# A change to a kernel

A Trainium2 kernel in raw Bass. Each change is traced through the code before it is run; then its result is given, and at the end why.

## The inputs

From the reference program:

~~~python
D_MODEL = 1024
BATCH = 1
SEQ = 256
DEPTH = 4
DEC_BATCH = 8
DEC_SEQ = 1
PAST_LEN = 256
PAGE_SIZE = 128
N_MIXERS = 3
N_RET_LAYERS = (DEPTH + 2) // 3
N_POOL_LAYERS = (DEPTH + 1) // 3
N_ATT_LAYERS = DEPTH // 3
RET_HEADS = 4
RET_DK = D_MODEL // RET_HEADS
RET_DV = 2 * D_MODEL // RET_HEADS
RET_CHUNK = 128
RET_IN = 2 * RET_HEADS * RET_DK + 2 * RET_HEADS * RET_DV
POOL_WINDOWS = (2, 4, 8, 16)
POOL_GROUPS = len(POOL_WINDOWS)
POOL_GW = D_MODEL // POOL_GROUPS
POOL_PREV = max(POOL_WINDOWS) - 1
ATT_GROUPS = ((128, 1), (512, 4), (2048, 16))
ATT_HEADS = 16
ATT_DH = D_MODEL // ATT_HEADS
ATT_IN = len(ATT_GROUPS) * 3 * ATT_HEADS * ATT_DH
FFN_HIDDEN = ((8 * D_MODEL + 3 * 256 - 1) // (3 * 256)) * 256
NORM_EPS = 1e-6
GN_EPS = 1e-5
NEG_INF = -1e30
kernel_name = 'hybrid_retention_pool_dilated_decoder_step'
_drawn_inputs = setup_inputs
def setup_inputs(seed: int = 0) -> dict:
    key = jax.random.key(seed)
    ks = jax.random.split(key, 16)
    d = D_MODEL
    def nrm(k, shape, scale=1.0):
        return jax.random.normal(k, shape, jnp.float32) * scale
    wb = [min(w, PAST_LEN) for (w, _) in ATT_GROUPS]
    return {
        'x_prompt': nrm(ks[0], (BATCH, SEQ, d)),
        'x_sample': nrm(ks[1], (DEC_BATCH, DEC_SEQ, d)),
        'state_ret': nrm(ks[2], (N_RET_LAYERS, DEC_BATCH, RET_HEADS, RET_DK, RET_DV)),
        'state_pool': nrm(ks[3], (N_POOL_LAYERS, DEC_BATCH, POOL_PREV, d)),
        'cache_kv_g0': nrm(ks[4], (N_ATT_LAYERS, DEC_BATCH, wb[0], 2, ATT_HEADS, ATT_DH)),
        'cache_kv_g1': nrm(ks[5], (N_ATT_LAYERS, DEC_BATCH, wb[1], 2, ATT_HEADS, ATT_DH)),
        'cache_kv_g2': nrm(ks[6], (N_ATT_LAYERS, DEC_BATCH, wb[2], 2, ATT_HEADS, ATT_DH)),
        'norm_gains': 1.0 + nrm(ks[7], (DEPTH, 4, d), 0.05),
        'w_in_ret': nrm(ks[8], (N_RET_LAYERS, d, RET_IN), d ** -0.5),
        'w_out_ret': nrm(ks[9], (N_RET_LAYERS, RET_HEADS * RET_DV, d), (RET_HEADS * RET_DV) ** -0.5),
        'w_grp_pool': nrm(ks[10], (N_POOL_LAYERS, POOL_GROUPS, POOL_GW, POOL_GW), POOL_GW ** -0.5),
        'scale_pool': 1.0 + nrm(ks[11], (N_POOL_LAYERS, d), 0.1),
        'w_in_attn': nrm(ks[12], (N_ATT_LAYERS, d, ATT_IN), d ** -0.5),
        'w_out_attn': nrm(ks[13], (N_ATT_LAYERS, d, d), d ** -0.5),
        'w_ffn_in': nrm(ks[14], (DEPTH, d, 2 * FFN_HIDDEN), d ** -0.5),
        'w_ffn_out': nrm(ks[15], (DEPTH, FFN_HIDDEN, d), FFN_HIDDEN ** -0.5),
    }
def setup_inputs(seed=0):
    import zlib
    import numpy as np
    out = dict(_drawn_inputs(seed))
    spreads = {}
    factors = {}
    for name, (base, spread) in spreads.items():
        noise = np.random.default_rng([zlib.crc32(name.encode()), seed]).standard_normal(out[name].shape)
        drawn = base * np.exp(spread * noise) if base else spread * noise
        out[name] = __import__('jax').numpy.asarray(drawn.astype(out[name].dtype))
    for name, factor in factors.items():
        out[name] = (out[name] * factor).astype(out[name].dtype)
    return out
~~~

## The kernel

This version passes the check below. Parts that the changes do not touch are left out, as marked.

~~~python
from contextlib import ExitStack
import numpy as np
import concourse.bass as bass
from concourse import mybir
F32 = mybir.dt.float32
F32R = mybir.dt.float32r
ALU = mybir.AluOpType
ACT = mybir.ActivationFunctionType
AX = mybir.AxisListType
P = 128
D = 1024
SEQ = 256
DECB = 8
T = SEQ + DECB
KD = D // P
# ... lines 16 to 18 left out
RH, RDK, RDV = 4, 256, 512
AH, ADH = 16, 64
# ... lines 21 to 25 left out
UC = 256
# ... lines 27 to 34 left out
def shape_tables():
# ... lines 36 to 56 left out
    att = np.zeros((P, ATT_TAB), np.float32)
    at = 0
    for c in range(2):
        for g, (w, dil) in enumerate(GROUPS):
# ... lines 61 to 65 left out
            at += (c + 1) * P
    for h in range(AH):
        att[:, at + h] = -s[0, h] * (P - n)
    b_new = np.full((P, AH), -1e30)
# ... lines 70 to 80 stand in the diff
     y_prompt, y_sample, ret_p, ret_s, pool_p, pool_s, kv0_p, kv0_s, kv1_p, kv1_s, kv2_p, kv2_s) = io
    caches, kv_p, kv_s = (cache0, cache1, cache2), (kv0_p, kv1_p, kv2_p), (kv0_s, kv1_s, kv2_s)
# ... lines 83 to 85 left out
    where = {}
    for sub in range(N_SUB):
# ... lines 88 to 124 left out
    for sub in range(N_SUB):
        end = where[sub + 1, "in"] if sub + 1 < N_SUB else NU
        whole = sub % 2 == 0 and sub // 2 % 3 == 0
        after = sub % 2 == 1 and sub // 2 % 3 == 0
# ... lines 129 to 131 left out
    pair_at = {}
    npair = 0
    for sub in range(N_SUB):
# ... lines 135 to 148 left out
    with ctx:
        def sb(name, shape, dt=F32, stack=ctx):
            return stack.enter_context(nc.sbuf_tensor(name, shape, dt))
        def sem(name):
            return ctx.enter_context(nc.semaphore(name))
        acc = ctx.enter_context(nc.psum_tensor("acc", [P, 4, 512], F32))
        mix = ctx.enter_context(nc.psum_tensor("mix", [P, 4, 512], F32))
# ... lines 156 to 160 left out
        sq = sb("sq", [P, KD, T])
        g_hi = sb("g_hi", [P, KD, T], F32R)
        g_lo = sb("g_lo", [P, KD, T], F32R)
# ... lines 164 to 166 left out
        rstd_post = sb("rstd_post", [P, T])
        rstd_pre = sb("rstd_pre", [P, T])
        ident, ones = tbase[:, 0:P], tbase[:, P:2 * P]
# ... lines 170 to 205 left out
        with ExitStack() as s:
            tatt = sb("tatt", [P, ATT_TAB], F32, s)
            aq = sb("aq", [P, 2, 3, 2, T], F32, s)
# ... lines 209 to 225 stand in the diff
        DT = tret[:, 0:RH * P].rearrange("p (h n) -> p h n", h=RH)
        XI = tret[:, RH * P:2 * RH * P].rearrange("p (h n) -> p h n", h=RH)
# ... lines 228 to 230 left out
        gT = sq[:, :, :].rearrange("p (r v) t -> p r v t", r=2)
        gstd, k_row = std, rstd_post[0:DECB, 0:RDK]
# ... lines 233 to 239 stand in the diff
        hi_split, lo_by_dve, lo_by_pool = sem("hi_split"), sem("lo_by_dve"), sem("lo_by_pool")
        unit_done, acc_read = sem("unit_done"), sem("acc_read")
# ... lines 242 to 244 left out
        ao_hi_ready, ao_lo_ready = sem("ao_hi_ready"), sem("ao_lo_ready")
# ... lines 246 to 269 left out
        prev_turned, prevT_ready, xn_ready, xn_turned, pout_ready, pool_stored = (
            sem("prev_turned"), sem("prevT_ready"), sem("xn_ready"), sem("xn_turned"), sem("pout_ready"),
# ... lines 272 to 278 stand in the diff
        srow_stored = [sem(f"srow_stored{i}") for i in range(2)]
# ... lines 280 to 285 stand in the diff
                        sem("dpv_read"))
# ... lines 287 to 298 left out
        def _(act):
            A = nc.scalar.activation
            def hi(u):
                if u >= NU:
                    return
                act.wait_ge(raw_landed[u % RAW], 16 * (u // RAW + 1))
                if u >= SPL:
                    act.wait_ge(unit_done, u - SPL + 1)
                A(w_hi[:, u % SPL, 0:size[u]], raw[:, u % RAW, 0:size[u]], ACT.Copy).then_inc(hi_split, 1)
            def pre_norm(sub):
                kind = 0 if sub % 2 == 0 else 2
# ... lines 310 to 463 left out
            def pool_mixer(sub):
                u0 = where[sub, "out"]
# ... lines 466 to 476 left out
                act.dma_start(pool_s[0, :, PREV - 1, :], pout[0:DECB, 1, :]).then_inc(pool_stored, 16)
                for g in range(4):
                    act.wait_ge(z_ready, g + 1)
                    A(g_hi[:, 2 * g:2 * g + 2, :], zf[:, g % 2], ACT.Copy).then_inc(z_hi_ready, 1)
                for p in range(4):
                    hi(u0 + p + 2)
                    post_square(sub, p)
# ... lines 484 to 503 stand in the diff
                    par = quad % 2
                    act.wait_ge(row_turned, n + 1)
                    dst = avrow[:, par, g] if kv else akrow
                    if kv == 0 and krows[0]:
                        act.wait_ge(kv_stored, 16 * krows[0])
                    if quad >= 2 and n % 6 == 0:
                        act.wait_ge(row_stored[par], 16 * 3 * (quad // 2))
                    if quad and n % 6 == 0:
                        act.wait_ge(srow_stored[1 - par], 16 * 6 * ((quad + 1) // 2))
                        act.wait_ge(new_in[1 - par], 16 * 6 * ((quad + 1) // 2))
                    A(dst, mix[:, 2, :].rearrange("p (c k) -> p c k", c=2), ACT.Copy)
                    A(srow[:, g, kv, :], mix[0:DECB, 3, 0:UC], ACT.Copy).then_inc(row_evac, 1)
                    act.wait_ge(row_evac, n + 1)
                    cols = slice(quad * UC, (quad + 1) * UC)
                    out = kv_p[g][0, 0].rearrange("w t h e -> w t (h e)")[:, kv, cols]
                    if g == 0:
                        src = dst[:, 1, :]
                    else:
                        out, src = out.rearrange("(c p) n -> p c n", p=P), dst
                    act.dma_start(out, src).then_inc(row_stored[par] if kv else kv_stored, 16)
                    if kv == 0:
                        krows[0] += 1
                    sout = kv_s[g][0, :, 0].rearrange("b t h e -> b t (h e)")[:, kv, cols]
                    act.dma_start(sout, srow[:, g, kv, :]).then_inc(srow_stored[par], 16)
                def exps(i):
# ... lines 529 to 583 stand in the diff
                for par in range(2):
                    act.wait_ge(row_stored[par], 16 * 6)
                    act.wait_ge(srow_stored[par], 16 * 12)
# ... lines 587 to 597 left out
            for j in range(6):
                act.wait_ge(fin_turned, j + 1)
                half = slice((j % 2) * 512, (j % 2) * 512 + 512)
                if j < 4:
                    A(rows_out[:, j // 2, half], mix[:, j, :], ACT.Copy).then_inc(fin_ready, 1)
# ... lines 603 to 609 left out
        def _(dve):
            TT, TS, STT = nc.vector.tensor_tensor, nc.vector.tensor_scalar, nc.vector.scalar_tensor_tensor
# ... lines 612 to 616 left out
            def link(ins):
                dve.wait_ge(dve_step, mark(ins))
            def wide(ap, n):
                return ap.unsqueeze(1).broadcast_to([ap.shape[0], n, ap.shape[-1]])
            def lo(u):
                if u >= NU or on_pool[u]:
                    return
                dve.wait_ge(hi_split, u + 1)
                TT(w_lo[:, u % SPL, 0:size[u]], raw[:, u % RAW, 0:size[u]],
                   w_hi[:, u % SPL, 0:size[u]].bitcast(F32), ALU.subtract).then_inc(lo_by_dve, 1)
            def pair_bank(pair):
                return acc[:, 2 * (pair % 2):2 * (pair % 2) + 2, 0:T]
# ... lines 629 to 792 left out
            def pool_mixer(sub):
# ... lines 794 to 805 left out
                for g, w in enumerate(WINDOWS):
                    pair = xn[:, 2 * g:2 * g + 2, :]
                    link(nc.vector.tensor_copy(pad[:, 0, :, 16:], pair[:, :, 0:SEQ]))
                    for lev in range(g + 1):
                        sh, src, dst = 2 ** lev, pad[:, lev % 2], pad[:, 1 - lev % 2, :, 16:]
                        if lev == g:
                            dst = wsum[:, :, 0:SEQ]
# ... lines 813 to 819 left out
                    TT(zf[:, g % 2], wsum[:], pair, ALU.subtract).then_inc(z_ready, 1)
                for p in range(4):
# ... lines 822 to 828 stand in the diff
                    a = 64 * (hh % 2)
# ... lines 830 to 911 stand in the diff
            for sub in range(N_SUB):
# ... lines 913 to 923 left out
        def _(pool):
            TT = nc.gpsimd.tensor_tensor
            def lo(u):
                if u >= NU or not on_pool[u]:
                    return
                pool.wait_ge(hi_split, u + 1)
                TT(w_lo[:, u % SPL, 0:size[u]], raw[:, u % RAW, 0:size[u]],
                   w_hi[:, u % SPL, 0:size[u]].bitcast(F32), ALU.subtract).then_inc(lo_by_pool, 1)
            def ret_mixer(sub):
                r = ret_subs.index(sub)
                u0 = where[sub, "in"]
# ... lines 935 to 952 left out
            def ffn(sub):
                lay = sub // 2
                u0 = where[sub, "in"]
                for j in range(KF // 2):
                    lo(u0 + 2 * j + 2)
                    pool.wait_ge(h_hi_ready, (KF // 2) * lay + j + 1)
                    TT(h_lo[:, 2 * j:2 * j + 2, :], hid[:, j % 2], h_hi[:, 2 * j:2 * j + 2, :].bitcast(F32),
                       ALU.subtract).then_inc(h_lo_ready, 1)
# ... lines 961 to 964 left out
            for sub in range(N_SUB):
                if sub % 2:
                    ffn(sub)
                elif sub == POOL_SUB:
                    pool.wait_ge(unit_done, where[sub, "in"])
                    nc.gpsimd.memset(pad[:], 0.0).then_inc(pad_zeroed, 1)
                    for g in range(4):
                        pool.wait_ge(z_hi_ready, g + 1)
                        TT(g_lo[:, 2 * g:2 * g + 2, :], zf[:, g % 2], g_hi[:, 2 * g:2 * g + 2, :].bitcast(F32),
                           ALU.subtract).then_inc(z_lo_ready, 1)
                    for p in range(4):
                        lo(where[sub, "out"] + p + 2)
# ... lines 977 to 984 stand in the diff
                    for p in range(4):
                        lo(where[sub, "out"] + p + 2)
# ... lines 987 to 989 left out
        def _(pe):
            MM, TR = nc.tensor.matmul, nc.tensor.transpose
            def proj(u, pair, x_hi, x_lo, ks, first=True, last=True, ready=None, at=0,
                     done=True, between=()):
                between = dict(enumerate(between))
# ... lines 995 to 998 left out
                if first and pair >= 2:
                    pe.wait_ge(acc_read, pair - 1)
# ... lines 1001 to 1020 left out
            def g_ready(sub):
                def wait(k):
                    pe.wait_ge(g_lo_ready, gbase(sub) + k + 1)
                return wait
# ... lines 1025 to 1030 left out
            def pre_stat(sub):
                column_sums([(sq[:, 0, :], (pre_summed, sub + 1)), (sq[:, 1, :], None)], stat)
# ... lines 1033 to 1064 left out
                def query(n):
                    g, b = 32 * r + n, n % 8
                    pe.wait_ge(st_updated, g + 1)
                    for vt in range(4):
                        for kt in range(2):
                            ins = MM(mix[:, 0, vt * 8 + b:vt * 8 + b + 1],
                                     st_out[:, g % 2, kt, vt * P:(vt + 1) * P],
                                     rq[:, (n // 8) % 2, kt, SEQ + b:SEQ + b + 1], start=(kt == 0), stop=(kt == 1))
                    ins.then_inc(qs_done, 1)
# ... lines 1074 to 1177 left out
            def ffn(sub):
                lay = sub // 2
                u0, uo = where[sub, "in"], where[sub, "out"]
                p0, po = pair_at[sub, "in"], pair_at[sub, "out"]
# ... lines 1182 to 1190 left out
            def pool_mixer(sub):
# ... lines 1192 to 1200 left out
                for bank in range(4):
                    for k in range(4):
                        a, b = (SEQ - PREV, SEQ) if bank < 2 else (SEQ, T)
                        ins = TR(mix[0:b - a, bank, k * P:(k + 1) * P], xn[:, 4 * (bank % 2) + k, a:b], ident)
                    ins.then_inc(xn_turned, 1)
                for g in range(4):
                    pe.wait_ge(z_lo_ready, g + 1)
# ... lines 1208 to 1222 stand in the diff
                        ins = TR(mix[0:DECB, 3, t * P:(t + 1) * P], src[:, t, SEQ:T], ident)
                    ins.then_inc(row_turned, 1)
                    turned[0] += 1
                def values(i):
                    quad, hh, c = i // 8, i % 8 // 2, i % 2
                    pe.wait_ge(pt_ready, i + 1)
                    if i:
                        pe.wait_ge(pv_read, i)
                    pe.wait_ge(row_evac, 6 * (quad + 1))
                    t = hh // 2
                    blocks = [(g, kb) for g in range(3) for kb in range(c + 1)]
                    for n, (g, kb) in enumerate(blocks):
                        ins = MM(mix[:, 1, 2 * P:3 * P], avrow[:, quad % 2, g, kb, t * P:(t + 1) * P],
                                 pT[:, n * P:(n + 1) * P], start=(n == 0), stop=(n == len(blocks) - 1))
                    ins.then_inc(pv_done, 1)
                def turn_probs(i):
                    n = 3 * (i % 2 + 1)
                    pe.wait_ge(p_ready, i + 1)
                    if i:
                        pe.wait_ge(pt_ready, i)
# ... lines 1243 to 1327 stand in the diff
                elif sub == POOL_SUB:
                    pool_mixer(sub)
                elif sub == ATT_SUB:
# ... lines 1331 to 1364 left out
~~~

## The check

Each version is built for the chip and then run in the instruction-level simulator with its race detector on. The run must end, and the outputs must be finite and agree with the reference within bounds. A version can fail by a data race, a semaphore race, a deadlock, NaN or inf, wrong values, a read of memory that it has not written, or a refusal by the build. The simulator fills memory that was never written with NaN and refuses most reads of bytes that still belong to an earlier tile.

## Change 1, to the kernel above

~~~diff
--- before.py
+++ after.py
@@ -70,11 +70,16 @@
     for h in range(AH):
         b_new[0:64, h] = -s[1, h] * 4.0 * (64 - n[0:64])
         b_new[64:80, h] = -s[2, h] * 16.0 * (16 - n[0:16])
-        b_new[96:99, h] = 0.0
+        b_new[list(NEW_ROW), h] = 0.0
     att[:, at + AH:at + 2 * AH] = b_new
+    at += 2 * AH
+    for b in range(DECB):
+        for j, g in enumerate((1, 1, 1, 1, 2, 2, 0, 1)):
+            att[[DECB * g + b, 32 + DECB * g + b], at + 8 * b + j] = 1.0
     return base, ret, pool, att
 RET_TAB = 2 * RH * P + RH + DECB
-ATT_TAB = 3 * P + 6 * P + 2 * AH
+NEW_ROW = (96, 112, 80)
+ATT_TAB = 3 * P + 6 * P + 2 * AH + 8 * DECB
 def trunk(nc, io):
     (x_prompt, x_sample, state_ret, state_pool, cache0, cache1, cache2, gains_d, w_in_ret, w_out_ret,
      w_grp, scale_pool, w_in_attn, w_out_attn, w_ffn_in, w_ffn_out, t_base, t_ret, t_pool, t_att,
@@ -209,17 +214,13 @@
             ak = sb("ak", [P, 2, 3, 2, T], F32, s)
             avrow = sb("avrow", [P, 2, 3, 2, UC], F32, s)
             srow = sb("srow", [DECB, 3, 2, UC], F32, s)
-            sc = sb("sc", [P, 2, 6 * P], F32, s)
+            sc0 = sb("sc0", [P, 3 * P], F32, s)
+            sc1 = sb("sc1", [P, 6 * P], F32, s)
             pT = sb("pT", [P, 6 * P], F32, s)
-            nmax = sb("nmax", [P, 2], F32, s)
-            lsum = sb("lsum", [P, 2], F32, s)
-            rl = sb("rl", [P, 2], F32, s)
             kc = sb("kc", [P, DECB, 2, UC], F32, s)
             vc = sb("vc", [P, DECB, 2, UC], F32, s)
-            dS = sb("dS", [P, 2, DECB, 4], F32, s)
-            dP = sb("dP", [32, 227], F32, s)
-            dPT = sb("dPT", [P, 2, 32], F32, s)
-            dst = sb("dst", [32, 4], F32, s)
+            qs = sb("qs", [P, UC], F32R, s)
+            qsel = sb("qsel", [P, 2, P], F32R, s)
         with ExitStack() as s:
             rows_out = sb("rows_out", [P, 2, D], F32, s)
             srows_out = sb("srows_out", [DECB, D], F32, s)
@@ -233,7 +234,19 @@
         av = sq[:, 0:2, :]
         akrow = sq[:, 4:6, 0:UC]
         dprod = sq[:, 2:4, 0:UC]
+        dP, dst = sq[0:32, 6, 0:UC], sq[0:32, 7, 2 * P:2 * P + 4]
+        dS = sq[:, 7, 0:64].rearrange("p (x b h) -> p x b h", x=2, b=DECB)
+        dPT = sq[:, 7, 64:128].rearrange("p (x n) -> p x n", x=2)
+        nmax, lsum, rl = rstd_post[:, 0:2], rstd_post[:, 2:4], rstd_post[:, 4:6]
+        qstage = sq[:, 7, 132:180].rearrange("p (t r) -> p t r", t=2)
+        sc = (sc0, sc1)
         TB = (tatt[:, 0:3 * P], tatt[:, 3 * P:9 * P])
+        def round_at(n):
+            m = n - 8
+            return 8 * (m // 9) + m % 9 if m >= 0 and m % 9 < 8 else None
+        def scores_in(i):
+            wide_bank = mix[:, 2:4, :] if i <= 24 else acc[:, 2 * (i % 2):2 * (i % 2) + 2, :]
+            return wide_bank.rearrange("p b n -> p (b n)")
         dbias = tatt[:, 9 * P:9 * P + 2 * AH].rearrange("p (x h) -> p x h", x=2)
         in_x, in_tab = sem("in_x"), sem("in_tab")
         raw_landed = [sem(f"raw_landed{i}") for i in range(RAW)]
@@ -272,7 +285,7 @@
             sem("pool_stored"))
         z_ready, z_hi_ready, z_lo_ready, pad_zeroed = (
             sem("z_ready"), sem("z_hi_ready"), sem("z_lo_ready"), sem("pad_zeroed"))
-        tab_att, cache_zeroed, cache_in = sem("tab_att"), sem("cache_zeroed"), sem("cache_in")
+        tab_att, cache_zeroed, kc_in, vc_in = sem("tab_att"), sem("cache_zeroed"), sem("kc_in"), sem("vc_in")
         row_turned, row_evac, kv_stored = sem("row_turned"), sem("row_evac"), sem("kv_stored")
         new_in = [sem(f"new_in{i}") for i in range(2)]
         row_stored = [sem(f"row_stored{i}") for i in range(2)]
@@ -280,6 +293,8 @@
         sc_done, sc_biased, max_ready, p_exp, rl_ready, p_ready = (
             sem("sc_done"), sem("sc_biased"), sem("max_ready"), sem("p_exp"), sem("rl_ready"), sem("p_ready"))
         pt_done, pt_ready, pv_done, pv_read = sem("pt_done"), sem("pt_ready"), sem("pv_done"), sem("pv_read")
+        qr_turned, qs_hi, qs_ready, qsel_ready = sem("qr_turned"), sem("qs_hi"), sem("qs_ready"), sem("qsel_ready")
+        q_staged = sem("q_staged")
         qb_done, qb_read, ds_ready, ds_turned, dmax_ready, dp_exp, dp_ready, dpt_done, dpt_ready, dpv_done, \
             dpv_read = (sem("qb_done"), sem("qb_read"), sem("ds_ready"), sem("ds_turned"), sem("dmax_ready"),
                         sem("dp_exp"), sem("dp_ready"), sem("dpt_done"), sem("dpt_ready"), sem("dpv_done"),
@@ -484,20 +499,20 @@
                 act.wait_ge(pool_stored, 48)
                 post_std(sub)
             def att_mixer(sub):
-                u0, p0 = where[sub, "in"], pair_at[sub, "in"]
-                act.wait_ge(cache_zeroed, 1)
+                u0, p0, uo = where[sub, "in"], pair_at[sub, "in"], where[sub, "out"]
+                act.wait_ge(cache_zeroed, 2)
                 act.dma_start(tatt[:], t_att).then_inc(tab_att, 16)
-                def caches_in(quad):
-                    for kv, buf in ((0, kc), (1, vc)):
-                        cols = slice(quad * UC, (quad + 1) * UC)
-                        def view(c):
-                            return c[0].rearrange("b w t h e -> w b t (h e)")[:, :, kv, cols]
-                        act.dma_start(buf[:, :, 0, :], view(cache0)).then_inc(cache_in, 16)
-                        v1 = cache1[0].rearrange("b (w s) t h e -> w b s t (h e)", s=4)[:, :, 0, kv, cols]
-                        act.dma_start(buf[0:64, :, 1, :], v1).then_inc(cache_in, 16)
-                        v2 = cache2[0].rearrange("b (w s) t h e -> w b s t (h e)", s=16)[:, :, 0, kv, cols]
-                        act.dma_start(buf[64:80, :, 1, :], v2).then_inc(cache_in, 16)
-                caches_in(0)
+                def cache_part(quad, kv):
+                    buf, landed = ((kc, kc_in), (vc, vc_in))[kv]
+                    cols = slice(quad * UC, (quad + 1) * UC)
+                    v0 = cache0[0].rearrange("b w t h e -> w b t (h e)")[:, :, kv, cols]
+                    act.dma_start(buf[:, :, 0, :], v0).then_inc(landed, 16)
+                    v1 = cache1[0].rearrange("b (w s) t h e -> w b s t (h e)", s=4)[:, :, 0, kv, cols]
+                    act.dma_start(buf[0:64, :, 1, :], v1).then_inc(landed, 16)
+                    v2 = cache2[0].rearrange("b (w s) t h e -> w b s t (h e)", s=16)[:, :, 0, kv, cols]
+                    act.dma_start(buf[64:80, :, 1, :], v2).then_inc(landed, 16)
+                cache_part(0, 0)
+                cache_part(0, 1)
                 krows = [0]
                 def row_out(n):
                     quad, g, kv = n // 6, n // 2 % 3, n % 2
@@ -529,55 +544,77 @@
                     c = i % 2
                     n = 3 * P * (c + 1)
                     act.wait_ge(max_ready, i + 1)
-                    A(sc[:, i % 2, 0:n], sc[:, i % 2, 0:n], ACT.Exp, bias=nmax[:, i % 2:i % 2 + 1],
+                    A(sc[i % 2][:, 0:n], sc[i % 2][:, 0:n], ACT.Exp, bias=nmax[:, i % 2:i % 2 + 1],
                       accum_out=lsum[:, i % 2:i % 2 + 1]).then_inc(p_exp, 1)
                     act.wait_ge(rl_ready, i + 1)
-                    A(sc[:, i % 2, 0:n], sc[:, i % 2, 0:n], ACT.Copy, scale=rl[:, i % 2:i % 2 + 1])\
+                    A(sc[i % 2][:, 0:n], sc[i % 2][:, 0:n], ACT.Copy, scale=rl[:, i % 2:i % 2 + 1])\
                         .then_inc(p_ready, 1)
                 def turned_out(i):
                     n = 3 * P * (i % 2 + 1)
                     act.wait_ge(pt_done, i + 1)
                     A(pT[:, 0:n], mix[:, 0:2, :].rearrange("p b n -> p (b n)")[:, 0:n], ACT.Copy)\
                         .then_inc(pt_ready, 1)
-                def decode(quad):
-                    act.wait_ge(dmax_ready, quad + 1)
-                    A(dP[:], mix[0:32, 2, 0:227], ACT.Exp, bias=dst[:, 0:1], accum_out=dst[:, 1:2])\
-                        .then_inc(dp_exp, 1)
+                def decode(quad, s):
+                    if s == 0:
+                        act.wait_ge(qr_turned, quad + 1)
+                        A(qs[0:3 * DECB, :], mix[0:3 * DECB, 2, 0:UC], ACT.Copy).then_inc(qs_hi, 1)
+                    if s <= 3:
+                        act.wait_ge(tab_att, 16)
+                        if quad or s:
+                            act.wait_ge(qb_done, 8 * quad + 2 * s)
+                        at = 9 * P + 2 * AH + 16 * s
+                        A(qsel[:].rearrange("p b (j r) -> p (b j) r", j=8),
+                          tatt[:, at:at + 16].unsqueeze(2).broadcast_to([P, 16, 16]), ACT.Copy).then_inc(qsel_ready, 1)
+                    if s == 5:
+                        act.wait_ge(dmax_ready, quad + 1)
+                        A(dP, mix[0:32, 2, 0:2 * P], ACT.Exp, bias=dst[:, 0:1], accum_out=dst[:, 1:2])\
+                            .then_inc(dp_exp, 1)
+                        if quad < 3:
+                            act.wait_ge(qb_read, 8 * quad + 8)
+                            cache_part(quad + 1, 0)
                 def new_rows(quad):
                     act.wait_ge(row_evac, 6 * (quad + 1))
+                    if quad:
+                        act.wait_ge(dpv_read, 2 * quad)
+                        cache_part(quad, 1)
                     for g in range(3):
                         for kv, buf in ((0, kc), (1, vc)):
-                            act.dma_start(buf[96 + g:97 + g, :, 1, :], srow[:, g, kv, :])\
+                            act.dma_start(buf[NEW_ROW[g]:NEW_ROW[g] + 1, :, 1, :], srow[:, g, kv, :])\
                                 .then_inc(new_in[quad % 2], 16)
-                for quad in range(5):
-                    for s in range(9):
-                        if quad == 4 and s > 8:
-                            break
-                        n = 9 * quad + s
-                        if quad < 4:
-                            hi(u0 + n + 2)
-                        prev_slot = n - 1
-                        if 0 <= prev_slot < 36 and prev_slot % 3:
-                            row_out(2 * (prev_slot // 3) + prev_slot % 3 - 1)
-                        if quad and s == 0:
-                            new_rows(quad - 1)
-                        if quad:
-                            if 1 <= s:
-                                turned_out(8 * (quad - 1) + s - 1)
-                            if s < 8:
-                                exps(8 * (quad - 1) + s)
-                            else:
-                                decode(quad - 1)
-                                if quad < 4:
-                                    act.wait_ge(dpv_read, quad)
-                                    caches_in(quad)
+                def ao_hi(k):
+                    A(g_hi[:, k, :], y[:, k, :], ACT.Copy).then_inc(ao_hi_ready, 1)
+                for n in range(36):
+                    quad, s = n // 9, n % 9
+                    hi(u0 + n + 2)
+                    if quad:
+                        decode(quad - 1, s)
+                    if n and (n - 1) % 3:
+                        row_out(2 * ((n - 1) // 3) + (n - 1) % 3 - 1)
+                    if quad and s == 0:
+                        new_rows(quad - 1)
+                    if round_at(n - 1) is not None:
+                        turned_out(round_at(n - 1))
+                    if round_at(n) is not None:
+                        exps(round_at(n))
+                row_out(23)
+                new_rows(3)
+                decode(3, 0)
+                for i in range(24, 32):
+                    if i < 31:
+                        exps(i + 1)
+                    turned_out(i)
+                    if i == 24:
+                        act.wait_ge(unit_done, u0 + 36)
+                        act.wait_ge(pv_read, 24)
+                        act.wait_ge(dpv_read, 6)
+                    if i < 30:
+                        ao_hi(i - 24)
+                    decode(3, i - 23)
                 act.wait_ge(kv_stored, 16 * 12)
-                for k in range(KD):
-                    if k == 0:
-                        act.wait_ge(pv_read, 32)
-                        act.wait_ge(dpv_read, 4)
-                    A(g_hi[:, k, :], y[:, k, :], ACT.Copy).then_inc(ao_hi_ready, 1)
-                uo = where[sub, "out"]
+                act.wait_ge(pv_read, 32)
+                act.wait_ge(dpv_read, 8)
+                for k in (6, 7):
+                    ao_hi(k)
                 for p in range(4):
                     hi(uo + p + 2)
                     post_square(sub, p)
@@ -822,7 +859,7 @@
                     lo(u0 + p + 2)
                     post_evac(sub, p, u0 + p)
             def att_mixer(sub):
-                u0, p0 = where[sub, "in"], pair_at[sub, "in"]
+                u0, p0, uo = where[sub, "in"], pair_at[sub, "in"], where[sub, "out"]
                 s_first = slopes()[0]
                 def pv_evac(i):
                     quad, hh, c = i // 8, i % 8 // 2, i % 2
@@ -830,82 +867,101 @@
                     dve.wait_ge(pv_done, i + 1)
                     nc.vector.tensor_copy(y[a:a + 64, 2 * quad + hh // 2, c * P:(c + 1) * P],
                                           mix[a:a + 64, 1, 2 * P:3 * P]).then_inc(pv_read, 1)
-                def scores(i):
+                def biased(i):
                     quad, hh, c = i // 8, i % 8 // 2, i % 2
                     n = 3 * P * (c + 1)
                     if i == 0:
                         dve.wait_ge(tab_att, 16)
                     dve.wait_ge(sc_done, i + 1)
-                    STT(sc[:, i % 2, 0:n], TB[c], -float(s_first[4 * quad + hh]),
-                        mix[:, 2:4, :].rearrange("p b n -> p (b n)")[:, 0:n], ALU.mult, ALU.add)\
-                        .then_inc(sc_biased, 1)
+                    STT(sc[i % 2][:, 0:n], TB[c], -float(s_first[4 * quad + hh]), scores_in(i)[:, 0:n],
+                        ALU.mult, ALU.add).then_inc(sc_biased, 1)
                     dve.wait_ge(sc_biased, i + 1)
-                    nc.vector.tensor_reduce(nmax[:, i % 2:i % 2 + 1], sc[:, i % 2, 0:n], AX.X, ALU.max,
+                    nc.vector.tensor_reduce(nmax[:, i % 2:i % 2 + 1], sc[i % 2][:, 0:n], AX.X, ALU.max,
                                             negate=True).then_inc(max_ready, 1)
+                def inverse(i):
                     dve.wait_ge(p_exp, i + 1)
                     nc.vector.reciprocal(rl[:, i % 2:i % 2 + 1], lsum[:, i % 2:i % 2 + 1]).then_inc(rl_ready, 1)
-                def decode(q):
-                    dve.wait_ge(cache_in, 16 * 6 * (q + 1))
-                    dve.wait_ge(new_in[q % 2], 16 * 6 * (q // 2 + 1))
-                    for b in range(DECB):
-                        dve.wait_ge(qb_done, 8 * q + b + 1)
-                        TT(dprod[:, 0, :], kc[:, b, 0, :], mix[:, 2 + b % 2, 0:UC], ALU.mult)
-                        TT(dprod[0:99, 1, :], kc[0:99, b, 1, :], mix[0:99, 2 + b % 2, UC:2 * UC], ALU.mult)\
-                            .then_inc(qb_read, 1)
-                        dve.wait_ge(qb_read, 8 * q + b + 1)
-                        nc.vector.tensor_reduce(dS[:, 0, b, :], dprod[:, 0, :].rearrange("p (h e) -> p h e", h=4),
-                                                AX.X, ALU.add)
-                        ins = nc.vector.tensor_reduce(dS[0:99, 1, b, :],
-                                                      dprod[0:99, 1, :].rearrange("p (h e) -> p h e", h=4),
-                                                      AX.X, ALU.add)
-                        link(ins)
-                    TT(dS[:, 0], dS[:, 0], wide(dbias[:, 0, 4 * q:4 * q + 4], DECB), ALU.add)
-                    TT(dS[0:99, 1], dS[0:99, 1], wide(dbias[0:99, 1, 4 * q:4 * q + 4], DECB), ALU.add)\
-                        .then_inc(ds_ready, 1)
-                    dve.wait_ge(ds_turned, q + 1)
-                    nc.vector.tensor_reduce(dst[:, 0:1], mix[0:32, 2, 0:227], AX.X, ALU.max, negate=True)\
-                        .then_inc(dmax_ready, 1)
-                    dve.wait_ge(dp_exp, q + 1)
-                    link(nc.vector.reciprocal(dst[:, 2:3], dst[:, 1:2]))
-                    TS(dP[:], dP[:], dst[:, 2:3], None, ALU.mult).then_inc(dp_ready, 1)
-                    dve.wait_ge(dpt_done, q + 1)
-                    nc.vector.tensor_copy(dPT[:, 0, :], mix[:, 3, 0:32])
-                    nc.vector.tensor_copy(dPT[0:99, 1, :], mix[0:99, 3, 32:64]).then_inc(dpt_ready, 1)
-                    dve.wait_ge(dpv_done, q + 1)
-                    for t in range(2):
+                def decode(q, s):
+                    if s == 0:
+                        dve.wait_ge(qs_hi, q + 1)
+                        TT(qs[32:32 + 3 * DECB, :], mix[0:3 * DECB, 2, 0:UC], qs[0:3 * DECB, :].bitcast(F32),
+                           ALU.subtract).then_inc(qs_ready, 1)
+                    if s == 1:
+                        dve.wait_ge(kc_in, 16 * 3 * (q + 1))
+                        dve.wait_ge(new_in[q % 2], 16 * 6 * (q // 2 + 1))
+                    if 1 <= s <= 4:
+                        for b in (2 * s - 2, 2 * s - 1):
+                            dve.wait_ge(qb_done, 8 * q + b + 1)
+                            TT(dprod, kc[:, b], mix[:, 2 + b % 2, :].rearrange("p (x n) -> p x n", x=2), ALU.mult)\
+                                .then_inc(qb_read, 1)
+                            dve.wait_ge(qb_read, 8 * q + b + 1)
+                            link(nc.vector.tensor_reduce(dS[:, :, b, :],
+                                                         dprod.rearrange("p x (h e) -> p x h e", h=4),
+                                                         AX.X, ALU.add))
+                    if s == 4:
+                        TT(dS, dS, dbias[:, :, 4 * q:4 * q + 4].unsqueeze(2).broadcast_to([P, 2, DECB, 4]),
+                           ALU.add).then_inc(ds_ready, 1)
+                    if s == 5:
+                        dve.wait_ge(ds_turned, q + 1)
+                        nc.vector.tensor_reduce(dst[:, 0:1], mix[0:32, 2, 0:2 * P], AX.X, ALU.max, negate=True)\
+                            .then_inc(dmax_ready, 1)
+                        dve.wait_ge(dp_exp, q + 1)
+                        link(nc.vector.reciprocal(dst[:, 2:3], dst[:, 1:2]))
+                        TS(dP, dP, dst[:, 2:3], None, ALU.mult).then_inc(dp_ready, 1)
+                    if s == 6:
+                        dve.wait_ge(vc_in, 16 * 3 * (q + 1))
+                        dve.wait_ge(dpt_done, q + 1)
+                        nc.vector.tensor_copy(sq[:, 7, 64:128], mix[:, 3, 2 * P:2 * P + 64])\
+                            .then_inc(dpt_ready, 1)
+                    if s >= 7:
+                        t = s - 7
+                        dve.wait_ge(dpv_done, 2 * q + t + 1)
                         for half in range(2):
                             a = 64 * half
-                            src = mix[a:a + 64, 2, 32 * t:32 * t + 32].rearrange("p (b h) -> p b h", h=4)
+                            src = mix[a:a + 64, 3, 320 + 32 * t:352 + 32 * t].rearrange("p (b h) -> p b h", h=4)
                             ins = nc.vector.tensor_copy(y[a:a + 64, 2 * q + t, SEQ:T], src[:, :, 2 * t + half])
-                    ins.then_inc(dpv_read, 1)
-                for quad in range(5):
-                    for s in range(9):
-                        n = 9 * quad + s
-                        if quad < 4:
-                            lo(u0 + n + 2)
-                            par, g, kind = quad % 2, s // 3, s % 3
-                            dve.wait_ge(unit_done, u0 + n + 1)
-                            if kind == 0:
-                                STT(aq[:, par, g], pair_bank(p0 + n), ADH ** -0.5, wide(rstd_pre[:], 2),
-                                    ALU.mult, ALU.mult).then_inc(acc_read, 1)
-                            else:
-                                TT(ak[:, par, g] if kind == 1 else av, pair_bank(p0 + n),
-                                   wide(rstd_pre[:], 2), ALU.mult).then_inc(acc_read, 1)
-                        if quad:
-                            a = 8 * (quad - 1) + s
-                            if s >= 2:
-                                pv_evac(a - 2)
-                            if s == 0 and quad >= 2:
-                                pv_evac(a - 1)
-                            if s < 8:
-                                scores(a)
-                        if quad and s == 8:
-                            decode(quad - 1)
-                pv_evac(31)
-                for k in range(KD):
+                        ins.then_inc(dpv_read, 1)
+                def ao_lo(k):
                     dve.wait_ge(ao_hi_ready, k + 1)
                     TT(g_lo[:, k, :], y[:, k, :], g_hi[:, k, :].bitcast(F32), ALU.subtract).then_inc(ao_lo_ready, 1)
-                uo = where[sub, "out"]
+                for n in range(36):
+                    quad, s = n // 9, n % 9
+                    lo(u0 + n + 2)
+                    if quad:
+                        decode(quad - 1, s)
+                    par, g, kind = quad % 2, s // 3, s % 3
+                    dve.wait_ge(unit_done, u0 + n + 1)
+                    if kind == 0:
+                        STT(aq[:, par, g], pair_bank(p0 + n), ADH ** -0.5, wide(rstd_pre[:], 2),
+                            ALU.mult, ALU.mult).then_inc(acc_read, 1)
+                    else:
+                        TT(ak[:, par, g] if kind == 1 else av, pair_bank(p0 + n),
+                           wide(rstd_pre[:], 2), ALU.mult).then_inc(acc_read, 1)
+                    if s == 7:
+                        dve.wait_ge(acc_read, p0 + n)
+                        if quad:
+                            dve.wait_ge(qr_turned, quad)
+                        nc.vector.tensor_copy(qstage.rearrange("p t (g b) -> p g t b", g=3),
+                                              aq[:, par, :, :, SEQ:T]).then_inc(q_staged, 1)
+                    if round_at(n - 2) is not None:
+                        pv_evac(round_at(n - 2))
+                    if round_at(n) is not None:
+                        biased(round_at(n))
+                        inverse(round_at(n))
+                decode(3, 0)
+                for i in range(24, 32):
+                    if i < 31:
+                        biased(i + 1)
+                    if i > 24:
+                        pv_evac(i - 1)
+                    if i < 31:
+                        inverse(i + 1)
+                    decode(3, i - 23)
+                    if i >= 26:
+                        ao_lo(i - 26)
+                pv_evac(31)
+                for k in (6, 7):
+                    ao_lo(k)
                 for p in range(4):
                     lo(uo + p + 2)
                     post_evac(sub, p, uo + p)
@@ -977,8 +1033,10 @@
                 elif sub == ATT_SUB:
                     pool.wait_ge(lo_by_pool, lo_count[where[sub, "in"] + 1])
                     pool.wait_ge(unit_done, where[sub, "in"])
-                    nc.gpsimd.memset(kc[64:96, :, 1, :], 0.0)
-                    nc.gpsimd.memset(vc[64:96, :, 1, :], 0.0).then_inc(cache_zeroed, 1)
+                    nc.gpsimd.memset(qs[:].bitcast(F32), 0.0).then_inc(cache_zeroed, 1)
+                    pool.wait_ge(cache_zeroed, 1)
+                    nc.gpsimd.memset(kc[64:P, :, 1, :], 0.0)
+                    nc.gpsimd.memset(vc[64:P, :, 1, :], 0.0).then_inc(cache_zeroed, 1)
                     pool.wait_ge(cache_zeroed, 1)
                     for n in range(36):
                         lo(where[sub, "in"] + n + 2)
@@ -1208,15 +1266,29 @@
                     proj(where[sub, "out"] + g, pair_at[sub, "out"] + g, g_hi, g_lo, [2 * g, 2 * g + 1])
             def att_mixer(sub):
                 u0, p0 = where[sub, "in"], pair_at[sub, "in"]
-                turned = [0]
+                uo, po = where[sub, "out"], pair_at[sub, "out"]
+                turned, scored = [0], [0]
+                def banks_free():
+                    if turned[0]:
+                        pe.wait_ge(row_evac, turned[0])
+                    if scored[0]:
+                        pe.wait_ge(sc_biased, min(scored[0], 25))
+                def decode_read(q, s):
+                    if s == 0:
+                        pe.wait_ge(qs_ready, q + 1)
+                    elif s <= 4:
+                        pe.wait_ge(qb_read, 8 * q + 2 * s)
+                    elif s == 5:
+                        pe.wait_ge(dp_exp, q + 1)
+                    elif s == 6:
+                        pe.wait_ge(dpt_ready, q + 1)
+                    else:
+                        pe.wait_ge(dpv_read, 2 * q + s - 6)
                 def turn_rows(m):
                     quad, g, kind = m // 9, m % 9 // 3, m % 3
                     src = ak[:, quad % 2, g] if kind == 1 else av
                     pe.wait_ge(acc_read, p0 + m + 1)
-                    if turned[0]:
-                        pe.wait_ge(row_evac, turned[0])
-                    if quad >= 1 and m % 9 == 1:
-                        pass
+                    banks_free()
                     for t in range(2):
                         for c in range(2):
                             TR(mix[:, 2, c * UC + t * P:c * UC + (t + 1) * P], src[:, t, c * P:(c + 1) * P], ident)
@@ -1243,85 +1315,100 @@
                     for j in range(n):
                         if j == 4:
                             pe.wait_ge(pv_read, i)
-                        ins = TR(mix[:, j // 4, (j % 4) * P:(j % 4 + 1) * P], sc[:, i % 2, j * P:(j + 1) * P], ident)
+                        ins = TR(mix[:, j // 4, (j % 4) * P:(j % 4 + 1) * P], sc[i % 2][:, j * P:(j + 1) * P], ident)
                     ins.then_inc(pt_done, 1)
                 def scores(i):
                     quad, hh, c = i // 8, i % 8 // 2, i % 2
                     a, t = 64 * (hh % 2), hh // 2
                     n = (c + 1) * P
-                    if i:
-                        pe.wait_ge(sc_biased, i)
-                    pe.wait_ge(row_evac, turned[0])
+                    if i <= 24:
+                        banks_free()
+                        pe.wait_ge(acc_read, p0 + 9 * quad + 8)
+                    else:
+                        pe.wait_ge(acc_read, p0 + 36)
+                        if i >= 27:
+                            pe.wait_ge(sc_biased, i - 1)
                     for g in range(3):
                         at = g * n
-                        ins = MM(mix[:, 2 + at // 512, at % 512:at % 512 + n],
-                                 aq[a:a + 64, quad % 2, g, t, c * P:(c + 1) * P],
+                        ins = MM(scores_in(i)[:, at:at + n], aq[a:a + 64, quad % 2, g, t, c * P:(c + 1) * P],
                                  ak[a:a + 64, quad % 2, g, t, 0:n], start=True, stop=True)
                     ins.then_inc(sc_done, 1)
-                def decode(q):
+                    scored[0] += 1
+                def decode(q, s):
                     par = q % 2
-                    pe.wait_ge(sc_biased, 8 * (q + 1))
-                    pe.wait_ge(row_evac, turned[0])
-                    for b in range(DECB):
-                        bank = 2 + b % 2
-                        if 8 * q + b - 1 > 0 and b >= 2:
-                            pe.wait_ge(qb_read, 8 * q + b - 1)
+                    banks_free()
+                    if s == 0:
+                        pe.wait_ge(q_staged, q + 1)
                         for t in range(2):
-                            def query(g):
-                                return aq[:, par, g, t, SEQ + b:SEQ + b + 1]
-                            MM(mix[:, bank, t * P:(t + 1) * P], query(0).broadcast_to([P, P]), ident,
+                            ins = TR(mix[0:3 * DECB, 2, t * P:(t + 1) * P], qstage[:, t], ident)
+                        ins.then_inc(qr_turned, 1)
+                    if s == 1:
+                        pe.wait_ge(qs_ready, q + 1)
+                    if 1 <= s <= 4:
+                        pe.wait_ge(qsel_ready, 4 * q + s)
+                        for b in (2 * s - 2, 2 * s - 1):
+                            MM(mix[:, 2 + b % 2, 0:UC], qsel[:, b % 2, 6 * 16:6 * 16 + 1].broadcast_to([P, P]), qs[:],
                                start=True, stop=True)
-                            cols = slice(UC + t * P, UC + (t + 1) * P)
-                            MM(mix[0:64, bank, cols], query(1).broadcast_to([P, 64]), ident, start=True, stop=True)
-                            MM(mix[64:96, bank, cols], query(2).broadcast_to([P, 32]), ident, start=True, stop=True)
-                            ins = MM(mix[96:99, bank, cols], aq[:, par, 0:3, t, SEQ + b], ident,
-                                     start=True, stop=True)
-                        ins.then_inc(qb_done, 1)
-                    pe.wait_ge(ds_ready, q + 1)
-                    TR(mix[0:32, 2, 0:P], dS[:, 0].rearrange("p b h -> p (b h)"), ident)
-                    TR(mix[0:32, 2, P:P + 99], dS[0:99, 1].rearrange("p b h -> p (b h)"), ident[0:99, 0:99])\
-                        .then_inc(ds_turned, 1)
-                    pe.wait_ge(dp_ready, q + 1)
-                    TR(mix[:, 3, 0:32], dP[:, 0:P], ident[0:32, 0:32])
-                    TR(mix[0:99, 3, 32:64], dP[:, P:P + 99], ident[0:32, 0:32]).then_inc(dpt_done, 1)
-                    pe.wait_ge(dpt_ready, q + 1)
-                    for b in range(DECB):
-                        for t in range(2):
-                            out = mix[:, 2, 32 * t + 4 * b:32 * t + 4 * b + 4]
-                            MM(out, vc[:, b, 0, t * P:(t + 1) * P], dPT[:, 0, 4 * b:4 * b + 4],
-                               start=True, stop=False)
-                            ins = MM(out, vc[0:99, b, 1, t * P:(t + 1) * P], dPT[0:99, 1, 4 * b:4 * b + 4],
-                                     start=False, stop=True)
-                    ins.then_inc(dpv_done, 1)
-                for quad in range(5):
-                    for s in range(9):
-                        n = 9 * quad + s
-                        if quad < 4:
-                            proj(u0 + n, p0 + n, g_hi, g_lo, KK, ready=g_ready(sub) if n == 0 else None)
-                            if n == 0:
-                                pre_stat(sub)
-                        if quad >= 2 and s == 0:
-                            pe.wait_ge(dpv_read, quad - 1)
-                        if 0 <= n - 1 < 36 and (n - 1) % 3:
-                            if quad and s > 0:
-                                pe.wait_ge(sc_biased, 8 * (quad - 1) + min(s, 8))
-                            turn_rows(n - 1)
-                        if quad:
-                            a = 8 * (quad - 1) + s
-                            if s >= 2:
-                                values(a - 2)
-                            if s == 0 and quad >= 2:
-                                values(a - 1)
-                            if s >= 1:
-                                turn_probs(a - 1)
-                            if s < 8:
-                                scores(a)
-                            else:
-                                decode(quad - 1)
+                            MM(mix[:, 2 + b % 2, UC:2 * UC], qsel[:, b % 2, :], qs[:], start=True, stop=True)\
+                                .then_inc(qb_done, 1)
+                    if s == 5:
+                        pe.wait_ge(ds_ready, q + 1)
+                        for x in range(2):
+                            ins = TR(mix[0:32, 2, x * P:(x + 1) * P], dS[:, x].rearrange("p b h -> p (b h)"), ident)
+                        ins.then_inc(ds_turned, 1)
+                    if s == 6:
+                        pe.wait_ge(dp_ready, q + 1)
+                        for x in range(2):
+                            ins = TR(mix[:, 3, 2 * P + 32 * x:2 * P + 32 * x + 32], dP[:, x * P:(x + 1) * P],
+                                     ident[0:32, 0:32])
+                        ins.then_inc(dpt_done, 1)
+                    if s >= 7:
+                        t = s - 7
+                        pe.wait_ge(dpt_ready, q + 1)
+                        for b in range(DECB):
+                            out = mix[:, 3, 320 + 32 * t + 4 * b:324 + 32 * t + 4 * b]
+                            for x in range(2):
+                                ins = MM(out, vc[:, b, x, t * P:(t + 1) * P], dPT[:, x, 4 * b:4 * b + 4],
+                                         start=(x == 0), stop=(x == 1))
+                        ins.then_inc(dpv_done, 1)
+                def ao_wait(k):
+                    pe.wait_ge(ao_lo_ready, k + 1)
+                for n in range(36):
+                    quad, s = n // 9, n % 9
+                    if n == 0:
+                        proj(u0, p0, g_hi, g_lo, KK, ready=g_ready(sub))
+                        pre_stat(sub)
+                    else:
+                        proj(u0 + n, p0 + n, g_hi, g_lo, KK,
+                             between=(lambda: decode(quad - 1, s),) if quad else ())
+                    if quad:
+                        decode_read(quad - 1, s)
+                    if n and (n - 1) % 3:
+                        turn_rows(n - 1)
+                    if round_at(n - 2) is not None:
+                        values(round_at(n - 2))
+                    if round_at(n - 1) is not None:
+                        turn_probs(round_at(n - 1))
+                    if round_at(n) is not None:
+                        scores(round_at(n))
+                turn_rows(35)
+                decode(3, 0)
+                for i in range(24, 32):
+                    if i < 31:
+                        scores(i + 1)
+                    if i > 24:
+                        values(i - 1)
+                    turn_probs(i)
+                    decode_read(3, i - 24)
+                    decode(3, i - 23)
+                    if i == 30:
+                        pe.wait_ge(sc_biased, 31)
+                        proj(uo, po, g_hi, g_lo, list(range(6)), last=False, ready=ao_wait, done=False)
                 values(31)
-                for p in range(4):
-                    proj(where[sub, "out"] + p, pair_at[sub, "out"] + p, g_hi, g_lo, KK,
-                         ready=(lambda k: pe.wait_ge(ao_lo_ready, k + 1)) if p == 0 else None)
+                pe.wait_ge(sc_biased, 32)
+                proj(uo, po, g_hi, g_lo, [6, 7], first=False, ready=ao_wait, at=6)
+                for p in range(1, 4):
+                    proj(uo + p, po + p, g_hi, g_lo, KK)
             for sub in range(N_SUB):
                 if sub % 2:
                     ffn(sub)
~~~

### Trace

1. The diff, hunk by hunk.
 - Table: adds `NEW_ROW = (96, 112, 80)` and 64 one-hot columns to `att`; `ATT_TAB` grows.
 - Buffers: `sc` is split into `sc0` and `sc1`. `dP`, `dst`, `dS`, `dPT`, `qstage` move into `sq`; `nmax`, `lsum`, `rl` move into `rstd_post`; `qs` and `qsel` (F32R) are new.
 - Helpers: `round_at`, and `scores_in`, which uses `mix` banks 2 and 3 up to round 24 and `acc` after that.
 - Semaphores: `kc_in`, `vc_in`, `qr_turned`, `qs_hi`, `qs_ready`, `qsel_ready`, `q_staged`.
 - ACT: split cache loads, staged `decode(quad, s)`, a 36-step loop and a tail over i = 24..31 with early `ao_hi`.
 - DVE: staged decode, `qstage` copies, a tail with `ao_lo(i - 26)`.
 - Pool: memsets of `qs`, then of `kc` and `vc` rows 64..127.
 - PE: `banks_free`, `decode_read`, decode placed in `between`, and a tail with an early partial output projection at `i == 30`.

2. Do the table's groups match the new rows? `(1, 1, 1, 1, 2, 2, 0, 1)` covers blocks of 16 partitions. Row 80 is in block 5 (group 2), row 96 in block 6 (group 0), row 112 in block 7 (group 1). `NEW_ROW[g]` gives 96, 112, 80 for g = 0, 1, 2, so they agree. The column `6 * 16` of `qsel` selects group 0 for the first half. Each one-hot column sums rows 8g+b and 32+8g+b, the hi and lo parts in `qs`.

3. Are the moved buffers disjoint and written before they are read? In `sq[:, 7]`: `dS` has 0..63, `dPT` 64..127, `qstage` 132..179, `dst` 256..259, below T = 264. `dP` is in `sq[0:32, 6]`, `av` in 0..1, `dprod` in 2..3, `akrow` in 4..5. Nothing overlaps. All 128 rows of `kc[:, b, 1]` are written: 0..63 and 64..79 by the cache loads, the rest by the memset, with new rows at 80, 96, 112. `qs` is zeroed before ACT passes `act.wait_ge(cache_zeroed, 2)`, and DVE and PE follow through `qs_hi` and `qs_ready`. The removed buffers total more columns than the new ones plus 64, so space shrinks.

4. Is the DVE subtract into `qs[32:56]` legal? One input is PSUM at partition 0, the other SBUF at partition 0, and the output starts at partition 32. Only one input comes from PSUM, which the Trainium skill's PSUM page allows.

5. Rounds: `round_at(8)` = 0, `round_at(15)` = 7, `round_at(16)` = None, `round_at(17)` = 8, `round_at(33)` = 23, `round_at(34)` = None, `round_at(35)` = 24. `scores(0)` at n = 8 waits for `acc_read` p0+8, so the key of step 7 is read out. `values(0)` at n = 10 needs `row_evac` 6, which ACT gives at n = 9.

6. Do banks 2 and 3 collide? Before each decode stage `banks_free` waits for `row_evac` and `sc_biased`. After it `decode_read` waits for the stage's reader: `qs_ready`, `qb_read` 8q+2s, `dp_exp`, `dpt_ready`, `dpv_read` 2q+1 and 2q+2 (the last stage, (3, 8), has no `decode_read` after it). At s = 5 DVE reads bank 2 before ACT does, through `dmax_ready`. The lines order every pair.

7. `qsel` reuse: ACT at (quad, s) waits for `qb_done` 8·quad+2s, which PE reaches in its own stage s for s = 1 to 3, and in stage 4 of the quad before for s = 0 (at (0, 0) there is no wait). PE at s waits for `qsel_ready` 4q+s, given by ACT at s-1. There is no cycle. For `vc`, `new_rows(1)` at n = 18 waits for `dpv_read` 2, given at n = 17; DVE waits for `vc_in` at s = 6, before PE reads `vc`.

8. The tail, first trip (i = 24). PE: `scores(25)` into `acc[:, 2:4]`, `turn_probs(24)`, `decode_read(3, 0)`, `decode(3, 1)`. DVE: `biased(25)`, `inverse(25)`, `decode(3, 1)`. ACT: `exps(25)`, `turned_out(24)`, `ao_hi(0)` after `pv_read` 24 and `dpv_read` 6, `decode(3, 1)`. Each wait is met by work placed earlier on the other queues.

9. A middle trip (i = 26). PE does `scores(27)` after `sc_biased` 26, then `values(25)`, `turn_probs(26)`, `decode(3, 3)`. DVE does `biased(27)`, `pv_evac(25)`, `inverse(27)`, `decode(3, 3)`, `ao_lo(0)`. `ao_hi_ready` is already 1 or more. This moves on.

10. Trip i = 30 on PE: `scores(31)`, `values(29)`, `turn_probs(30)`, `decode_read(3, 6)`, `decode(3, 7)`, `pe.wait_ge(sc_biased, 31)`, then `proj(uo, po, g_hi, g_lo, list(range(6)), last=False, ready=ao_wait, done=False)`. The list includes k = 5, and `pe.wait_ge(ao_lo_ready, k + 1)` then asks for 6. Who gives 6? DVE runs `ao_lo(i - 26)`: i = 26, 27, 28, 29, 30 give k = 0, 1, 2, 3, 4. After DVE's trip i = 30 the count is 5. The sixth comes from `ao_lo(5)` in trip i = 31.

11. Can DVE reach `ao_lo(5)`? In trip 31, `if i > 24: pv_evac(i - 1)` comes first: `pv_evac(30)` executes `dve.wait_ge(pv_done, 31)`. That increment comes from PE's `values(30)`, issued at `if i > 24: values(i - 1)` in PE trip 31, after the projection of trip 30. DVE's `decode(3, 8)` also precedes `ao_lo(5)`; it waits for `dpv_done` 8, from PE's `decode(3, 8)`, again in PE trip 31. So PE waits for `ao_lo_ready` 6 while DVE waits for `pv_done` 31, and each increment lies behind the other's wait.

12. Could something else break this cycle? `ao_lo` is called only by DVE, and no other printed line increments `ao_lo_ready`. ACT gives `ao_hi(5)` at i = 29, which does not help. The body of `proj` is partly left out, but `ready` takes k in `g_ready` the same way, and a projection of k = 5 needs `g_lo[:, 5, :]`, which `ao_lo(5)` writes. If `proj` did not wait for it, PE would read bytes that nothing orders. PE takes its waits in program order, so `values(30)` cannot pass the projection.

13. Remaining places. The early projection and `scores(31)` use different `acc` pairs only if po is even; `pair_at` is left out, so this stays open. After the tail, `ao_hi` and `ao_lo` for 6 and 7 follow `pv_read` 32 and `dpv_read` 8, which are never reached. The race pairs in steps 6 to 9 closed on printed waits.

14. Weighing: the cycle of steps 10 and 11 does not depend on timing, and nothing earlier was found to fail. The forecast is a stop late in the attention mixer, with PE held at `ao_lo_ready` 6 and DVE at `pv_done` 31. The remaining doubt is an earlier refusal or race in lines left out.

Verdict before the run: it deadlocks (chance of passing: 4 in 100).

### Result

The version deadlocked.

~~~text
DeadlockException: Deadlock detected!
simulate(): machine quiescent with 60 timeline(s) still parked — deadlock:
  core 0 I-14666: parked on SemWait { wait: SyncWait { sync_type: semaphore, id: 117, ant_name: Some("ao_lo_ready"), wait_mode: sem_ge_imm, wait_value: Some(6), wait_reg: None }, receive_overhead_ns: 29 }
  core 0 I-20
~~~

## Trying a fix

Steps 10 and 11 found this fault: the message's `ao_lo_ready` with wait_value 6 is PE's early projection at `i == 30`, which needs `ao_lo(5)`, placed in DVE trip 31 by `ao_lo(i - 26)`. The message is cut at `I-20`. A repair must place `ao_lo(5)` within DVE trip 30.

~~~diff
--- before.py
+++ after.py
@@ -958,6 +958,6 @@
                         inverse(i + 1)
                     decode(3, i - 23)
-                    if i >= 26:
-                        ao_lo(i - 26)
+                    if 25 <= i <= 30:
+                        ao_lo(i - 25)
                 pv_evac(31)
                 for k in (6, 7):
~~~

Trips 25 to 30 now give k = 0 to 5, each after the `ao_hi(k)` of ACT's previous trip. In trip 30 DVE needs `pv_done` 30 and `dpv_done` 7, both issued by PE before the projection, so the cycle is gone. The bound at 30 keeps `ao_lo(6)` behind `pv_evac(31)`. The risks are the parity of `po`, left out, and a race or wrong value in the long rewritten mixer that the stop hid. Chance of passing: 77 in 100.

The patched version passed the check.

The run confirms that the fault is cured: the patched version ended with no race reported and outputs within bounds; it was not run on a chip. It gives up nothing: the early projection stays at `i == 30`, and `ao_lo(0)` to `ao_lo(5)` each come one trip sooner. The cause's "A repair must place `ao_lo(5)` within DVE trip 30" is too strong: by the printed order, leaving k = 5 to the projection after `values(31)` breaks the cycle too.

## Why change 1 failed

The decisive rule is in the code: an engine's stream runs in order, so a wait cannot be met if the matching increment stands behind a wait that this engine itself must release later. Before the change PE started the output projection after `values(31)`, so no wait for `ao_lo_ready` held back a `pv_done` that DVE needed.

A chip would hang too: the Trainium skill's page on debugging hangs names an unsatisfiable set of semaphore waits as a usual cause.

The trace in hindsight. The forecast was right, and steps 10 and 11 decided it. The message confirms PE's demand; DVE parked at `pv_done` 31 stays an inference from the code.

Step 12 rests partly on the left-out body of `proj`; the message settles that its k = 5 wait is real. Step 13's doubt about po and `scores(31)` rests on the left-out `pair_at`. The patched version still starts the projection after `sc_biased` 31, with no wait for 32, and passed with the race detector on, which speaks for an even po, though the line that sets it is not printed.

To carry over. When a projection is moved early into a software-pipelined tail, count for its highest k which trip of the other engine gives that increment, and check whether the other engine, anywhere before that increment, waits for work this engine issues after the projection.
